# A change to a kernel

A Trainium2 kernel in raw Bass. Each change is traced through the code before it is run; then its result is given, and at the end why.

## The inputs

From the reference program:

~~~python
D_MODEL = 1024
BATCH = 1
SEQ = 256
DEPTH = 2
HEAD_DIM = 64
HEADS_A = 8
HEADS_B = 8
HEADS_C = 8
WIDTH = HEADS_A * HEAD_DIM
N_BRANCH = 3
ROPE_DIM = HEAD_DIM // 4
ROPE_THETA = 500000.0
MOBA_BLOCK = 256
MOBA_TOPK = 3
MOBA_Q_CHUNK = 32
IDX_HEADS = 8
IDX_DIM = 64
DSA_TOPK_MAX = 256
Q_BLOCK = 128
RMS_EPS = 1e-6
SECTION_SIZES = (
    WIDTH, WIDTH, WIDTH, WIDTH,
    WIDTH, WIDTH, WIDTH, WIDTH,
    WIDTH, WIDTH, WIDTH, WIDTH,
    IDX_HEADS * IDX_DIM, IDX_DIM, IDX_HEADS,
    HEADS_C,
    N_BRANCH * D_MODEL,
)
D_IN = sum(SECTION_SIZES)
SPLIT_POINTS = tuple(int(v) for v in np.cumsum(SECTION_SIZES)[:-1])
GRID_W = 64
CTX_LEN = 256
N_FOURIER_GROUPS = 4
FOURIER_GROUP_DIM = D_MODEL // 8
FOURIER_WIDTH = N_FOURIER_GROUPS * FOURIER_GROUP_DIM
N_SGU_HEADS = 4
SGU_HEAD_DIM = D_MODEL // 8
SGU_WIDTH = N_SGU_HEADS * SGU_HEAD_DIM
CHUNK = 128
EVEN_IN_WIDTH = FOURIER_WIDTH + 2 * SGU_WIDTH
EVEN_OUT_WIDTH = FOURIER_WIDTH + SGU_WIDTH
NA_HEADS = 16
def setup_inputs(seed=0):
    out = dict(first_inputs(seed))
    for name, value in second_inputs(seed + 1).items():
        if name != "x":
            out[name + "_2"] = value
    return out
def setup_inputs(seed=0):
    import zlib
    import numpy as np
    out = dict(_drawn_inputs(seed))
    spreads = {}
    factors = {'norm_gain': 3.842,
     'even_b_s_2': 3.418,
     'odd_q_g_2': 8.0,
     'odd_k_g_2': 8.0,
     'odd_rpb_2': 38.052,
     'ffn_conv_b_2': 8.0}
    for name, (base, spread) in spreads.items():
        noise = np.random.default_rng([zlib.crc32(name.encode()), seed]).standard_normal(out[name].shape)
        drawn = base * np.exp(spread * noise) if base else spread * noise
        out[name] = __import__('jax').numpy.asarray(drawn.astype(out[name].dtype))
    for name, factor in factors.items():
        out[name] = (out[name] * factor).astype(out[name].dtype)
    return out
~~~

## The kernel

This version passes the check below. Parts that the changes do not touch are left out, as marked.

~~~python
from contextlib import ExitStack
import numpy as np
import concourse.bass as bass
from concourse import mybir
F32 = mybir.dt.float32
F32R = mybir.dt.float32r
ALU = mybir.AluOpType
ACT = mybir.ActivationFunctionType
AX = mybir.AxisListType
P = 128
D = 1024
KC = D // P
SEQ = 256
CTX = 256
DEPTH = 2
# ... lines 16 to 28 left out
TOPK = 64
DMA_SCRATCH = 16 * 1024
SBUF_BYTES = 224 * 1024
SLOTS = 4
UNIT = 2048
# ... lines 34 to 47 stand in the diff
_n = 0
for _name, _count in (("norm_gain", 16), ("final_gain", 8), ("norm1", 16), ("norm2", 16), ("conv_w", 132),
                      ("conv_b", 44), ("c", 8), ("c_ctx", 8), ("q_g", 1), ("k_g", 1), ("pad", 6), ("ada_b", 96)):
    ROWS[_name] = _n
    _n += _count
VROWS = 384
assert _n <= VROWS
def constants():
    t = {}
    i = np.arange(P)
    t["ident"] = np.eye(P, dtype=np.float32)
    inv = np.power(np.float32(500000.0), -np.arange(0, 16, 2, dtype=np.float32) / np.float32(16))
    ang = np.arange(SEQ, dtype=np.float32)[:, None] * inv[None, :].astype(np.float32)
    cos, sin = np.cos(ang.astype(np.float32)), np.sin(ang.astype(np.float32))
    rc, rs = np.ones((P, SEQ), np.float32), np.zeros((P, SEQ), np.float32)
# ... lines 63 to 106 left out
        self.layer = 0
    def step(self, *names):
        self.count[self.part] += 1
        for name in names:
            self.names[(self.part, name)] = self.count[self.part]
        return 1
# ... lines 113 to 130 left out
    def at(self, name, before=False):
        if before and self.part == "layer":
            return self.layer * self.total("layer") + (self.total("start") + self.known.get(("layer", name), 0))
        for part in (self.part, "layer", "start"):
            if (part, name) in self.known and not (before and part == "end"):
                return self.value(part, self.known[(part, name)])
        assert not self.known, name
        return 1
# ... lines 139 to 154 left out
BATCHES = [(x, qt, hg) for x in "iabc" for qt in range(2) for hg in range(2)]
TURNS = {2 * k + 6: k for k in range(4, len(BATCHES))}
TURN_AT = {k: (6, 11) if k in (7, 15) else (3, 9) for k in TURNS.values()}
def layer_order():
    order, ada = [], [0]
# ... lines 160 to 163 left out
    for n, (kind, i) in enumerate(layer_units()):
        order.append(("unit", kind, i))
        if n in ADA_AT:
# ... lines 167 to 174 left out
        if n >= 4 and n % 2 == 0:
            if k < len(BATCHES):
                order.append(("scores", k))
            if 4 <= k - 1 < len(BATCHES):
                order.append(("values", k - 1))
# ... lines 180 to 185 stand in the diff
            order += [("small turn",), ("h", 0), ("log f",), ("rope", "ki")]
        if n == 3:
            order.append(("csum",))
        if n in (3, 5):
            order.append(("rope", {3: "qa", 5: "ka"}[n]))
# ... lines 191 to 218 left out
UNITS = [(kind, i) for what, *rest in ORDER if what == "unit" for kind, i in [rest]]
# ... lines 220 to 234 left out
    order = [("final root",), ("second root",)]
# ... lines 236 to 240 left out
        order.extend((what, NORM[kind], c, s) for c in chunks for what in ("squares", "sums"))
# ... lines 242 to 385 left out
def program(nc, ins, out, known):
    with ExitStack() as ctx:
        at = [DMA_SCRATCH]
        def sb(name, shape, dt=F32, offset=None):
            size = 4 * int(np.prod(shape[1:]))
            if offset is None:
                offset = at[0]
                at[0] += (size + 31) // 32 * 32
            return nc.alloc_sbuf_tensor_at(name, shape, dt, offset=offset)
        def bank(name, shape):
            return ctx.enter_context(nc.psum_tensor(name, shape, F32))
        def sem(name):
            return ctx.enter_context(nc.semaphore(name))
# ... lines 399 to 401 left out
        ada_raw = sb("ada_raw", [P, UNIT])
        ident = sb("ident", [P, P])
        ones = sb("ones", [P, P])
        vec = sb("vec", [P, VROWS])
        mod = sb("mod", [P, DEPTH, 48, 2])
# ... lines 407 to 422 left out
        qk = [sb(f"qk{s}", [P, 8, SEQ]) for s in range(2)]
# ... lines 424 to 432 left out
        probs = [sb(f"probs{s}", [P, 4, SEQ]) for s in range(2)]
# ... lines 434 to 454 left out
        add_parts = sb("add_parts", [P, 2 * PACK])
        s_cols = sb("s_cols", [P, KC, S_AT + 32])
        token_rstd1 = sb("token_rstd1", [P, 2])
        fbias = sb("fbias", [P, DEPTH, 8])
        fbias_now = sb("fbias_now", [P, 8])
        w_f = sb("w_f", [P, 2, 16])
        f_abs = sb("f_abs", [P, 2, 8])
        f_min = sb("f_min", [P, 2, 8])
        f_log = sb("f_log", [P, 2, 8])
        csum_q = sb("csum_q", [P, 2, 8])
        negmax = sb("negmax", [P, 2, 4])
# ... lines 466 to 475 stand in the diff
        c_t_at = at[0]
        c_t = sb("c_t", [P, KC, CTX])
        root_at = at[0]
        m_root = sb("m_root", [P, 512])
        m_rstd = sb("m_rstd", [P, 512])
# ... lines 481 to 484 left out
        assert h2_hi_at % 512 == 448
# ... lines 486 to 528 left out
        out_sb = sb("out_sb", [P, 2, D], offset=h2_at)
        c_in = sb("c_in", [P, 2, D], offset=f_hi_at)
        c_n = sb("c_n", [P, 2, D], offset=f_hi_at + 8192)
        last_sq = sb("last_sq", [P, 8, SEQ], offset=f_lo_at)
        y_sq = sb("y_sq", [P, 2, 2, SEQ], offset=f_lo_at + 8192)
        used2 = max(used2, area + 16384)
        late_raw = (ada_raw, sb("late_raw", [P, UNIT], offset=h2_at))
        s_row = sb("s_row", [P, 2, D], offset=h2_at + 8192)
# ... lines 537 to 542 stand in the diff
        banks_g = bank("banks_g", [P, BANKS, 512])
        bank_g = [banks_g[:, i, :] for i in range(BANKS)]
        bank_s = bank("bank_s", [P, 4, SEQ])
        bank_t = bank("bank_t", [P, 4, P])
        bank_o = bank("bank_o", [P, 512])
        bank_m = bank("bank_m", [P, 512])
# ... lines 549 to 554 stand in the diff
        x_loaded = [sem(f"x_loaded{n}") for n in range(2)]
        half_loaded, half_lo = sem("half_loaded"), sem("half_lo")
        consts_loaded, rope_loaded = sem("consts_loaded"), sem("rope_loaded")
        small_loaded = sem("small_loaded")
        stored = sem("stored")
        ctx_loaded = [sem(f"ctx_loaded{t}") for t in range(2)]
        end_loaded = sem("end_loaded")
        ctx_ready, ctx_turned, ctx_h, ctx_split = (sem(n) for n in ("ctx_ready", "ctx_turned", "ctx_h", "ctx_split"))
        ctx_high = sem("ctx_high")
        odd_loaded = sem("odd_loaded")
        bias_loaded = [sem(f"bias_loaded{n}") for n in range(3)]
        dve_start = sem("dve_start")
        x_gained, x_squared, first_lo = sem("x_gained"), sem("x_squared"), sem("first_lo")
        sp_passed, dve_passed, pe_passed = sem("sp_passed"), sem("dve_passed"), sem("pe_passed")
        pe_, act_, dve_, pool_ = (Steps(known.get(n)) for n in ("pe", "act", "dve", "pool"))
        every = (pe_, act_, dve_, pool_)
        def enter(part, layer=0):
# ... lines 572 to 590 left out
        FINISH = ((0, 4), (4, 7), (7, KC))
        def finish_bank(n, t):
            flat = [bank_s[:, 2 * t_:2 * t_ + 2, :].rearrange("p a b -> p (a b)") for t_ in range(2)]
            flat += [bank_o[:, :], bank_t[:, :, :].rearrange("p a b -> p (a b)")]
            c0, c1 = FINISH[n]
# ... lines 596 to 620 left out
        def _(sp):
# ... lines 622 to 624 left out
            sp.dma_start(vec_in, ins["vectors"].rearrange("(a p) f -> p a f", p=P)).then_inc(vec_loaded, 16)
# ... lines 626 to 629 left out
            for layer in range(DEPTH):
# ... lines 631 to 634 left out
                for u, (kind, i) in enumerate(UNITS):
                    before = (u - SLOTS) % len(UNITS)
                    if layer or u >= SLOTS:
                        sp.wait_ge(pe_steps, pe_.at(f"unit{before}", before=u < SLOTS))
                        sp.sem_inc(sp_passed, 1)
# ... lines 640 to 645 left out
                    else:
                        dst = slot.rearrange("p (c n) -> p c n", c=KC)
                        if kind == "out":
                            src = ins["w_out"][layer:layer + 1].rearrange("l (c p) n -> (l p) c n", p=P)[
# ... lines 650 to 653 left out
                            src = columns(Q_IDX0 + i * 256, 256)
                        else:
                            section = "abc".index(kind[1]) * 4 + "qkvg".index(kind[0])
                            src = columns(section * WIDTH + i * 256, 256)
                    if (layer, u) == (0, 0):
# ... lines 659 to 664 stand in the diff
                            sp.wait_ge(pe_steps, pe_.at("values15"))
                        sp.dma_start(c_in[:, t, :], ins["ctx"][0, t * P:t * P + P, :]).then_inc(ctx_loaded[t], 16)
                    if u == (1 if layer else 2):
                        if layer:
                            sp.wait_ge(pe_steps, pe_.at("small", before=True))
                        sp.dma_start(w_small[:, :, :], columns(K_IDX0, 80)).then_inc(small_loaded, 16)
                    if (layer, u) == (0, 2):
                        for dst, src in ((rope[:, :, :], ins["rope"]), (pick[:, :], ins["pick"]),
                                         (fbias[:, :, :].rearrange("p l h -> p (l h)"),
                                          ins["forget_bias"].rearrange("(o l) h -> o (l h)", o=1
                                                                       ).to_broadcast([P, DEPTH * 8]))):
                            sp.dma_start(dst, src).then_inc(rope_loaded, 16)
                    if (layer, u) == (0, 3):
                        for dst, src in ((upto[:, :, :], ins["upto"]), (causal[:, :, :], ins["causal"]),
                                         (add_parts[:, :], ins["add_parts"])):
# ... lines 680 to 687 stand in the diff
            enter("end")
            for u, (kind, i) in enumerate(END_UNITS):
                if u >= SLOTS:
                    sp.wait_ge(pe_steps, pe_.at(f"unit{u - SLOTS}"))
                else:
                    sp.wait_ge(pe_steps, pe_.at(f"unit{len(UNITS) + u - SLOTS}", before=True))
                if u in LATE_LOAD:
# ... lines 695 to 701 stand in the diff
                                     ).then_inc(s_loaded, 16)
                    elif n > 1:
                        sp.wait_ge(dve_steps, dve_.at(f"late ada{LATE[n - 2]}"))
                    sp.dma_start(late_raw[n % 2][:, :].rearrange("p (m k) -> p m k", m=2),
                                 ins["ada_t"][256 * t:256 * t + 256, :].rearrange("(m p) k -> p m k", p=P)
# ... lines 707 to 709 left out
                if kind in ("up0", "up1"):
                    src = ins["w_up"][int(kind[2])].rearrange("(c p) (g n) -> p c g n", p=P, g=2)
                    for gv in range(2):
                        sp.dma_start(slot.rearrange("p (c g n) -> p c g n", c=KC, g=2)[:, :, gv, :],
# ... lines 714 to 720 left out
                else:
                    dst = slot.rearrange("p (c n) -> p c n", c=KC)
                    name, c0 = {"f": ("even_in", 0), "u": ("even_in", 512), "vs": ("even_in", 1024),
# ... lines 724 to 726 left out
                sp.dma_start(dst, src).then_inc(raw_loaded[u % SLOTS], 16)
                if u == 2:
                    sp.dma_start(w_s[:, :, :], ins["w_s"].rearrange("g p q -> p g q")).then_inc(end_loaded, 16)
# ... lines 730 to 732 left out
                    sp.dma_start(dft_c[:, :], ins["dft_c"]).then_inc(end_loaded, 16)
                    sp.dma_start(dft_t[:, :, :, :], ins["dft_t"]).then_inc(end_loaded, 16)
            for n, (c0, c1) in enumerate(FINISH):
                cols = slice(c0 * P, c1 * P)
                sp.wait_ge(act_steps, act_.at(f"out{n}"))
                sp.dma_start(out.rearrange("o (t p) f -> p (o t) f", p=P)[:, :, cols], out_sb[:, :, cols]
                             ).then_inc(stored, 16)
            sp.wait_ge(stored, 16 * len(FINISH))
        @block.tensor
        def _(pe):
            enter("start")
            pe.sem_inc(pe_steps, pe_.total("layer") or 1)
# ... lines 745 to 752 left out
            last.then_inc(pe_steps, pe_.step("vec turned"))
# ... lines 754 to 763 left out
            def sum_squares(layer):
                if layer == 0:
                    pe.wait_ge(act_steps, act_.at("vec"))
# ... lines 767 to 769 left out
                pe.wait_ge(dve_steps, dve_.at("gated15", before=True))
# ... lines 771 to 777 left out
            def turn(k, kt):
                pe.wait_ge(dve_steps, dve_.at(f"probs{k}"))
                if (k, kt) == (4, 0):
                    pe.wait_ge(act_steps, act_.at(f"turned15 {BATCHES[15][1]}", before=True))
# ... lines 782 to 790 left out
            for layer in range(DEPTH):
# ... lines 792 to 795 left out
                for what, *arg in ORDER:
                    if what == "unit":
# ... lines 798 to 812 left out
                        for j in range(2 if kind == "branch" else 1):
# ... lines 814 to 819 left out
                            else:
                                pe.wait_ge(act_steps, act_.at(f"empty{b3}", before=k < BANKS))
# ... lines 822 to 860 left out
                    elif what == "ada":
# ... lines 862 to 864 left out
                        pe.wait_ge(ada_loaded, layer * (16 * PACK) + 16 * (i + 1))
                        pe.sem_inc(pe_passed, 1)
                        k = JOBS[("ada", i, 0)]
                        b3 = (k - BANKS) % len(JOBS)
                        if evacuator(JOB_AT[b3][0]) == "dve":
                            pe.wait_ge(dve_steps, dve_.at(f"empty{b3}", before=k < BANKS))
                        else:
                            pe.wait_ge(act_steps, act_.at(f"empty{b3}", before=k < BANKS))
# ... lines 873 to 879 left out
                        last.then_inc(pe_steps, pe_.step(f"ada{i}"))
                    elif what == "ctx turn" and layer == DEPTH - 1:
                        b, = arg
                        if b == 0:
                            pe.wait_ge(ctx_ready, 8)
                            pe.wait_ge(dve_steps, dve_.at("masked15"))
                            pe.wait_ge(act_steps, act_.at(f"turned15 {BATCHES[15][1]}"))
                            pe.wait_ge(dve_steps, dve_.at("mod now"))
# ... lines 888 to 892 left out
                    elif what == "ada turn":
                        i, = arg
                        pe.wait_ge(pool_steps, pool_.at(f"ada sum{PACK * (i + 1) - 1}"))
                        if i == 0:
                            pe.wait_ge(consts_loaded, 16 * CONSTS)
                            pe.wait_ge(dve_steps, dve_.at("mod now", before=True))
# ... lines 899 to 905 left out
                        last.then_inc(pe_steps, pe_.step(f"ada turn{i}"))
# ... lines 907 to 916 left out
                    elif what == "small":
                        pe.wait_ge(dve_steps, dve_.at("small lo"))
                        pe.wait_ge(dve_steps, dve_.at("mod now", before=True))
# ... lines 920 to 1091 left out
            def finish(n):
                c0, c1 = FINISH[n]
# ... lines 1094 to 1403 left out
        def _(act):
            enter("start")
            act.sem_inc(act_steps, act_.total("layer") or 1)
            act.dma_start(ident[:, :], ins["ident"]).then_inc(vec_loaded, 16)
# ... lines 1408 to 1412 left out
            act.wait_ge(pe_steps, pe_.at("vec turned"))
            nc.scalar.activation(vec[:, :].rearrange("p (a b) -> p a b", a=3), bank_t[:, 0:3, :], ACT.Copy
                                 ).then_inc(act_steps, act_.step("vec"))
# ... lines 1416 to 1442 left out
            for layer in range(DEPTH):
                enter("layer", layer)
                act_.again()
                def high(u):
# ... lines 1447 to 1450 left out
                    act.wait_ge(pe_steps, pe_.at(f"unit{(u - SLOTS) % len(UNITS)}", before=AHEAD <= u < SLOTS))
# ... lines 1452 to 1458 left out
                for what, *arg in ORDER:
                    if what == "unit":
# ... lines 1461 to 1463 left out
                        if u + AHEAD < len(UNITS):
                            high(u + AHEAD)
                        if u in TURNS and BATCHES[TURNS[u]][1]:
                            turned_out(TURNS[u], 1)
                        for j in range(2 if kind == "branch" else 1):
# ... lines 1469 to 1474 stand in the diff
                                    act.wait_ge(pe_steps, pe_.at("scores3" if kind == "qb" else "scores7"))
                                c = (0 if kind[0] == "q" else 4) + 2 * i
                                dst = qk[SETS[kind[1]]][:, c:c + 2, :]
                            elif kind[0] == "v":
                                dst = v[SETS[kind[1]]][:, :, i * 256:i * 256 + 256]
# ... lines 1480 to 1505 left out
                    elif what == "ada":
                        i, = arg
                        act.wait_ge(pe_steps, pe_.at(f"ada{i}"))
                        dst = ada_row[:, :]
                        if i == 0:
                            act.wait_ge(pe_steps, pe_.at("ada turn0", before=True))
                            dst = ada_sum[:, :]
                        elif i != 1:
                            act.wait_ge(pool_steps, pool_.at(f"ada sum{i - 1}"))
# ... lines 1515 to 1520 stand in the diff
                        if layer < DEPTH - 1:
                            squares(i)
                        else:
                            nc.scalar.activation(last_sq[:, 2 * i:2 * i + 2, :], x_t[:, 2 * i:2 * i + 2, :], ACT.Square
# ... lines 1525 to 1527 left out
                    elif what == "x gain":
                        i, = arg
                        act.wait_ge(dve_steps, dve_.at(f"empty{JOBS[('out', i, 0)]}"))
                        if layer == DEPTH - 1 and i >= 2:
                            act.wait_ge(x_squared, 2 * i + 1)
                        for c in (2 * i, 2 * i + 1):
                            if layer < DEPTH - 1:
# ... lines 1535 to 1546 left out
                    elif what == "ctx prep" and layer == DEPTH - 1:
                        i, = arg
                        if i == 0:
                            act.wait_ge(dve_steps, dve_.at("gated15"))
                            for t in range(2):
                                act.wait_ge(ctx_loaded[t], 16)
                                nc.scalar.activation(c_n[:, t, :], c_in[:, t, :], ACT.Square,
                                                     accum_out=token_root[:, 2 + t:3 + t]).then_inc(ctx_ready, 1)
# ... lines 1555 to 1563 left out
                    elif what == "sumsq":
# ... lines 1565 to 1568 left out
                        nc.scalar.activation(token_root1[:, :], bank_o[:, SUM_COL:SUM_COL + 2] if layer else
                                             token_root1[:, :], ACT.Sqrt,
                                             scale=1.0 / D, bias=eps[:, 0:1]).then_inc(act_steps, act_.step("root"))
                        act.wait_ge(small_loaded, layer * 16 + 16)
                        act.wait_ge(pe_steps, pe_.at("small", before=True))
                        act.wait_ge(pool_steps, pool_.at(f"ada sum{PACK - 1}", before=True))
# ... lines 1575 to 1580 left out
                    elif what == "h":
# ... lines 1582 to 1584 left out
                        if half == 0:
                            act.wait_ge(pe_steps, pe_.at(f"unit{len(UNITS) - 1}", before=True))
                        nc.scalar.activation(h_hi[:, c, :], h[:, c, :], ACT.Copy
                                             ).then_inc(act_steps, act_.step(f"h hi{half}"))
                    elif what == "small":
                        act.wait_ge(pe_steps, pe_.at("small"))
                        act.wait_ge(dve_steps, dve_.at("picked", before=True))
# ... lines 1592 to 1609 left out
                    elif what == "scores":
# ... lines 1611 to 1620 left out
                        else:
                            act.wait_ge(dve_steps, dve_.at(f"negmax{k}"))
                            for s in range(4):
                                last = nc.scalar.activation(pb[:, s, 0:nk], pb[:, s, 0:nk], ACT.Exp,
                                                            bias=negmax[:, k % 2, s:s + 1],
                                                            accum_out=rowsum[:, k % 2, s:s + 1])
# ... lines 1627 to 1643 left out
            def high(u):
                n = size(END_UNITS[u][0])
                act.wait_ge(raw_loaded[u % SLOTS], end_value[u])
                act.wait_ge(pe_steps, pe_.at(f"unit{len(UNITS) - SLOTS + u if u < SLOTS else u - SLOTS}",
                                             before=u < SLOTS))
# ... lines 1649 to 1676 left out
            for what, *arg in END:
# ... lines 1678 to 1694 left out
                elif what == "x norm":
                    c, = arg
                    act.wait_ge(dve_steps, dve_.at(f"x norm{c}"))
                    nc.scalar.activation(h2_hi[:, c, 0:SEQ], h2[:, c, 0:SEQ], ACT.Identity,
                                         bias=mod[:, 0, mod_col(0) + c, 0:1]).then_inc(act_steps, act_.step(f"x hi2 {c}"))
# ... lines 1700 to 1782 left out
                elif what == "norm sum":
                    tag, s_ = arg
                    two = slice(2 * s_, 2 * s_ + 2)
                    if tag == "01":
                        act.wait_ge(dve_steps, dve_.at("mod now", before=True))
# ... lines 1788 to 1903 left out
                elif what == "finish":
                    n, = arg
                    c0, c1 = FINISH[n]
# ... lines 1907 to 1917 left out
        def _(pool):
            enter("start")
            pool.sem_inc(pool_steps, pool_.total("layer") or 1)
# ... lines 1921 to 1925 left out
            for layer in range(DEPTH):
                enter("layer", layer)
                pool_.again()
                before = "rope r"
                for what, *arg in ORDER:
# ... lines 1931 to 1951 left out
                    before = "rope " + x
# ... lines 1953 to 1970 left out
        def _(dve):
            enter("start")
            dve.sem_inc(dve_steps, dve_.total("layer") or 1)
# ... lines 1974 to 1979 left out
            def add_squares(i, n):
# ... lines 1981 to 1983 left out
                nc.vector.tensor_tensor(to, to, qk[0][:, 2 * i:2 * i + 2, :], ALU.add).then_inc(x_squared, 1)
# ... lines 1985 to 2013 left out
            for layer in range(DEPTH):
# ... lines 2015 to 2027 left out
                def normalize(k):
# ... lines 2029 to 2034 left out
                    nc.vector.tensor_tensor(pb, pb, rowinv[:, :].rearrange("p (s o) -> p s o", o=1).to_broadcast(
                        [P, 4, nk]), ALU.mult).then_inc(dve_steps, dve_.step(f"probs{k}"))
                u = 0
                pending = None
                for what, *arg in ORDER:
                    if what == "unit":
# ... lines 2041 to 2046 left out
                        for j in range(2 if kind == "branch" else 1):
# ... lines 2048 to 2052 left out
                            if kind == "branch":
# ... lines 2054 to 2059 left out
                                nc.vector.scalar_tensor_tensor(dst, gt, 1.0, gb, ALU.add, ALU.mult).then_inc(
                                    dve_steps, dve_.step("y", *([] if n else [f"empty{k}"])))
                                if n:
                                    own()
                                    nc.vector.tensor_tensor(h[:, c:c + 2, :], h[:, c:c + 2, :], branch_y[:, :, :],
                                                            ALU.add).then_inc(dve_steps, dve_.step(f"empty{k}"))
                            elif kind == "out":
                                own()
                                nc.vector.tensor_tensor(x_t[:, 2 * i:2 * i + 2, :], gb, x_t[:, 2 * i:2 * i + 2, :],
                                                        ALU.add).then_inc(dve_steps, dve_.step(f"empty{k}"))
                            else:
                                gg = g[SETS[kind[1]]][:, 2 * i:2 * i + 2, :]
                                dve.wait_ge(act_steps, act_.at(f"tanh{k}"))
                                nc.vector.scalar_tensor_tensor(gg, gg, 1.0, gb, ALU.add, ALU.mult).then_inc(
# ... lines 2074 to 2098 left out
                    elif what == "ctx prep" and layer == DEPTH - 1 and arg[0] == 1:
# ... lines 2100 to 2102 left out
                        nc.vector.scalar_tensor_tensor(
                            m_gain[:, :, :], mod[:, 0, mod_col(1):mod_col(1) + KC, :], 1.0,
                            vec[:, n:n + KC].rearrange("p (c o) -> p c o", o=1).to_broadcast([P, KC, 2]),
                            ALU.add, ALU.mult).then_inc(ctx_ready, 1)
# ... lines 2107 to 2144 left out
                    elif what == "small turn":
# ... lines 2146 to 2150 left out
                        for t in range(2):
# ... lines 2152 to 2154 left out
                            nc.vector.scalar_tensor_tensor(w_f[:, t, 8:16], wf[:, t, 8:16], token_rstd1[:, t:t + 1],
                                                           fbias_now[:, :], ALU.mult, ALU.add).then_inc(
# ... lines 2157 to 2194 left out
                    elif what == "scores":
# ... lines 2196 to 2199 left out
                        if x == "i":
                            dve.wait_ge(act_steps, act_.at(f"relu{k}"))
                            for s in range(4):
# ... lines 2203 to 2207 left out
                                else:
                                    nc.vector.scalar_tensor_tensor(isc[:, 0:nk], pb[:, s, 0:nk], w_f[:, qt, hh:hh + 1],
                                                                   isc[:, 0:nk], ALU.mult, ALU.add).then_inc(
                                        dve_steps, dve_.step(f"index{k}"))
                            if hg == 1:
                                own()
                                nc.vector.scalar_tensor_tensor(work[:, 0:nk], causal[:, qt, 0:nk], FILL / NEG,
                                                               isc[:, 0:nk], ALU.mult, ALU.add).then_inc(
                                    dve_steps, dve_.step("ranked"))
                        else:
# ... lines 2218 to 2220 left out
                            nc.vector.scalar_tensor_tensor(pb[:, :, 0:nk], bank_s[:, :, 0:nk], SCALE, mask,
                                                           ALU.mult, ALU.add).then_inc(dve_steps,
# ... lines 2223 to 2243 left out
                    elif what == "topk":
# ... lines 2245 to 2254 left out
                        if r == 3:
# ... lines 2256 to 2259 left out
                            nc.vector.scalar_tensor_tensor(picked[:, qt, 0:nk], work[:, 0:nk], -NEG,
                                                           causal[:, qt, 0:nk], ALU.mult, ALU.add).then_inc(
                                dve_steps, dve_.step("picked"))
                    elif what == "values":
                        k, = arg
                        x, qt, hg = BATCHES[k]
# ... lines 2266 to 2272 left out
                    elif what == "o low":
                        k, = arg
                        x, qt, hg = BATCHES[k]
                        t = slice(qt * P, qt * P + P)
                        dve.wait_ge(act_steps, act_.at(f"o hi{k}"))
                        c = 4 * "abc".index(x) + 2 * hg
# ... lines 2279 to 2284 stand in the diff
                        of = slice(2 * PACK * layer, 2 * PACK * (layer + 1))
                        bias_ = vec[:, ROWS["ada_b"] + 2 * PACK * layer:ROWS["ada_b"] + 2 * PACK * (layer + 1)]
                        nc.vector.tensor_tensor(
                            mod[:, :, :, :].rearrange("p l c s -> p (l c) s")[:, of, :].rearrange(
                                "p (u m) s -> p m u s", m=2),
                            bank_m[:, ADA_COL:ADA_COL + 4 * PACK].rearrange("p (m u s) -> p m u s", m=2, s=2),
                            bias_.rearrange("p (u m o) -> p m u o", m=2, o=1).to_broadcast([P, 2, PACK, 2]),
                            ALU.add).then_inc(dve_steps, dve_.step("mod now"))
# ... lines 2293 to 2302 left out
            def gain_all(tag):
# ... lines 2304 to 2307 left out
                nc.vector.scalar_tensor_tensor(
                    m_gain[:, :, 0:ns], mod[:, ly, mod_col(3 * w + 1):mod_col(3 * w + 1) + KC, 0:ns], 1.0,
                    vec[:, col:col + KC].rearrange("p (c o) -> p c o", o=1).to_broadcast([P, KC, ns]),
                    ALU.add, ALU.mult).then_inc(dve_steps, dve_.step("m gain"))
# ... lines 2312 to 2349 left out
            for what, *arg in END:
                if what in ("ahead", "ahead lo"):
                    low(END_U[tuple(arg)])
                elif what == "late ada":
# ... lines 2354 to 2356 left out
                    if n == 0:
                        dve.wait_ge(act_steps, act_.at("s row"))
                    w = late_raw[n % 2][:, :].rearrange("p (m k) -> p m k", m=2)
                    for s_ in range(2 if t < 8 else 1):
                        for m in range(2):
                            own()
                            nc.vector.scalar_tensor_tensor(late_all[:, :], w[:, m, :], 1.0, s_row[:, s_, :], ALU.mult,
                                                           ALU.mult, accum_out=late_sum[:, s_, 2 * t + m:2 * t + m + 1]
                                                           ).then_inc(dve_steps, dve_.step(f"late ada{t}"))
                elif what == "late mod":
# ... lines 2367 to 2370 left out
                    nc.vector.tensor_tensor(mod[:, 1, of, 0], late_sum[:, 0, of], vec[:, b0 + 24 * n:b0 + 24 * n + 24],
                                            ALU.add).then_inc(dve_steps, dve_.step(f"late mod{n}"))
# ... lines 2373 to 2377 left out
                elif what == "part" and arg[0] != "vs":
# ... lines 2379 to 2382 left out
                    for m in range(2 if kind == "eo" else 1):
# ... lines 2384 to 2386 left out
                        nc.vector.scalar_tensor_tensor(xs, end_bank(k)[:, m * SEQ:m * SEQ + SEQ], gate, xs,
                                                       ALU.mult, ALU.add).then_inc(dve_steps, dve_.step(f"empty{k}"))
# ... lines 2389 to 2410 left out
                elif what == "x split":
                    c, = arg
                    dve.wait_ge(act_steps, act_.at(f"x hi2 {c}"))
                    nc.vector.scalar_tensor_tensor(h2_lo[:, c, 0:SEQ], h2[:, c, 0:SEQ],
                                                   mod[:, 0, mod_col(0) + c, 0:1], h2_hi[:, c, 0:SEQ].bitcast(F32),
                                                   ALU.add, ALU.subtract).then_inc(dve_steps, dve_.step(f"x split{c}"))
# ... lines 2417 to 2422 left out
                elif what == "unit":
# ... lines 2424 to 2435 left out
                    if up:
# ... lines 2437 to 2440 left out
                        for tap, to, of in ((0, slice(1, SEQ), slice(0, SEQ - 1)), (2, slice(0, SEQ - 1), slice(1, SEQ))):
                            own()
                            nc.vector.scalar_tensor_tensor(cv[:, :, to], gb[:, :, of], conv_col(ly, tap, i),
                                                           cv[:, :, to], ALU.mult, ALU.add).then_inc(
# ... lines 2445 to 2449 left out
                    for j in range(end_jobs(kind, i)):
# ... lines 2451 to 2465 left out
                        for m, s_, src in todo:
                            xs = x_streams[s_][:, m, :]
                            nc.vector.scalar_tensor_tensor(xs, src, mod[:, ly, part + m, s_:s_ + 1], xs,
                                                           ALU.mult, ALU.add).then_inc(dve_steps,
# ... lines 2470 to 2474 left out
                elif what == "sums":
# ... lines 2476 to 2479 left out
                    if c:
                        own()
                        t = slice(s_ * SEQ, s_ * SEQ + SEQ)
                        nc.vector.tensor_tensor(h2[:, 0, t], h2[:, 0, t], h2[:, c, t], ALU.add).then_inc(
# ... lines 2484 to 2490 left out
                elif what == "chunk":
# ... lines 2492 to 2502 left out
                    else:
                        nc.vector.scalar_tensor_tensor(h2_lo[:, c, t], h2[:, c, t], shift, h2_hi[:, c, t].bitcast(F32),
                                                       ALU.add, ALU.subtract).then_inc(
# ... lines 2506 to 2516 left out
                elif what == "v norm":
# ... lines 2518 to 2521 left out
                    nc.vector.tensor_reduce(v_sum[:, :], v_sq[:, :, :].rearrange("p t (g c) -> p (t g) c", g=4), AX.X,
                                            ALU.add).then_inc(dve_steps, dve_.step("v sum"))
# ... lines 2524 to 2561 left out
                elif what == "qk spread":
                    x, half = arg
                    nt = SEQ if x == "q" else 512
                    for c in range(4 * half, 4 * half + 4):
# ... lines 2566 to 2569 left out
                        nc.vector.scalar_tensor_tensor(dst, dst, vec[:, n:n + 1], src, ALU.mult, ALU.mult).then_inc(
                            dve_steps, dve_.step(f"normed{x}{c}"))
                elif what == "near scores":
# ... lines 2573 to 2578 left out
                    nc.vector.tensor_tensor(sbk[:, :, 0:SEQ], sbk[:, :, 0:SEQ], backwards(bt), ALU.add).then_inc(
# ... lines 2580 to 2601 left out
def vectors(inputs):
    parts = [inputs["norm_gain"], inputs["final_gain"], inputs["norm1_g_2"], inputs["norm2_g_2"],
             inputs["ffn_conv_w_2"], inputs["ffn_conv_b_2"], inputs["c_2"], inputs["c_ctx_2"],
             inputs["odd_q_g_2"], inputs["odd_q_g_2"], inputs["odd_k_g_2"], inputs["odd_k_g_2"],
             np.zeros(6 * P, np.float32), inputs["ada_b_2"]]
    flat = np.concatenate([np.asarray(a).reshape(-1) for a in parts])
    return np.concatenate([flat, np.zeros(VROWS * P - flat.size, np.float32)]).reshape(VROWS, P)
def kernel(**inputs):
    import concourse.bacc as bacc
    from concourse.bass_utils import run_bass_kernel_spmd as run
    arrays = {name: np.ascontiguousarray(inputs[key]) for name, key in (
        ("x", "x"), ("w_in", "w_in"), ("w_branch", "w_branch"), ("w_out", "w_out"), ("forget_bias", "forget_bias"),
        ("ada_w", "ada_w_2"), ("ctx", "ctx_2"), ("w_up", "ffn_w_up_2"), ("w_down", "ffn_w_down_2"))}
    for name, key in (("even_in", "even_w_in_2"), ("even_out", "even_w_out_2"), ("w_s", "even_w_s_2"),
                      ("b_s", "even_b_s_2"), ("qkv", "odd_w_qkv_2"), ("odd_out", "odd_w_o_2")):
        arrays[name] = np.ascontiguousarray(inputs[key][0])
# ... lines 2618 to 2623 stand in the diff
    def build(known):
        nc = bacc.Bacc("TRN2", target_bir_lowering=False, num_devices=1)
        ins = {n: nc.dram_tensor(n, a.shape, mybir.dt.from_np(a.dtype), kind="ExternalInput").ap()
               for n, a in arrays.items()}
        out = nc.dram_tensor("out", (1, SEQ, D), F32, kind="ExternalOutput").ap()
        return nc, program(nc, ins, out, known)
    nc, known = build({})
    nc, again = build(known)
    assert known == again
    r = run(nc, [arrays], core_ids=[0])
    return r.results[0]["out"]
~~~

## The check

Each version is built for the chip and then run in the instruction-level simulator with its race detector on. The run must end, and the outputs must be finite and agree with the reference within bounds. A version can fail by a data race, a semaphore race, a deadlock, NaN or inf, wrong values, a read of memory that it has not written, or a refusal by the build. The simulator fills memory that was never written with NaN and refuses most reads of bytes that still belong to an earlier tile.

## Change 1, to the kernel above

~~~diff
--- before.py
+++ after.py
@@ -34,14 +34,16 @@
 BANKS = 3
 ADA_COL = 256
 SUM_COL = 384
-ADA_AT = (2, 4, 6, 8, 10, 12, 14, 16, 18, 20, 22, 28)
+ADA_AT = (2, 4, 6, 8, 10, 12, 14, 16, 18, 20)
 PACK = len(ADA_AT)
 MOD_UNITS = 24
+ROW_UNITS = MOD_UNITS // DEPTH - PACK
+ROWS_AT = {38: (0,), 39: (1, 2), 40: (3, 4, 5), 41: (6,), 42: (7,)}
 LATE_AT = {("up0", 3 + n): 8 + n for n in range(8)}
 LATE_AT.update({("down0", n): 16 + n // 2 if n % 2 else n // 2 for n in range(8)})
 LATE_AT.update({("up0", 11 + n): 20 + n // 2 if n % 2 else 4 + n // 2 for n in range(8)})
 LATE = tuple(LATE_AT.values())
-assert sorted(LATE) == list(range(MOD_UNITS)) and DEPTH * PACK == MOD_UNITS
+assert sorted(LATE) == list(range(MOD_UNITS))
 S_AT = 2 * (PACK - 1)
 AHEAD = 2
 ROWS = {}
@@ -180,6 +182,9 @@
         if n >= 5 and n % 2 == 1:
             if 4 <= k - 1 < len(BATCHES):
                 order.append(("o low", k - 1))
+        if n == 36:
+            order.append(("row s",))
+        order.extend(("row", p) for p in ROWS_AT.get(n, ()))
         if n == 1:
             order += [("spread",), ("small",), ("rope", "qi")]
         if n == 2:
@@ -466,10 +471,11 @@
         rowsum = sb("rowsum", [P, 2, 4])
         rowinv = sb("rowinv", [P, 4])
         top8 = sb("top8", [P, 8])
-        at[0] += 448
+        at[0] += 448 + 224
         s_f = sb("s_f", [P, 2, KC])
         token_r = sb("token_r", [P, 2, 4])
         fg_gain = sb("fg_gain", [P, KC])
+        row_sum = sb("row_sum", [P, 2, 2 * ROW_UNITS])
         kept = at[0]
         used1 = at[0]
         at[0] = base
@@ -537,6 +543,9 @@
         late_all = sb("late_all", [P, D], offset=area + 8192)
         late_sum = sb("late_sum", [P, 2, 48], offset=area + 12288)
         assert used2 <= kept - 128, (used2, kept)
+        s_rows = qk[1][:, :, :].rearrange("p c t -> p (c t)").rearrange("p (s k) -> p s k", s=2)
+        row_all = probs[1][:, :, :].rearrange("p c t -> p (c t)")
+        row_raw = (ada_raw[:, :], qk[0][:, :, :].rearrange("p c t -> p (c t)"))
         x_in = h[:, :, :].rearrange("p c t -> p (c t)").rearrange("p (t f) -> p t f", t=2)
         vec_in = qk[0][:, 0:2, :].rearrange("p a b -> p (a b)")[:, 0:VROWS].rearrange("p (a b) -> p a b", a=3)
         assert used1 <= SBUF_BYTES, used1
@@ -549,6 +558,7 @@
         pe_steps, act_steps, dve_steps, pool_steps = (sem(f"{n}_steps") for n in ("pe", "act", "dve", "pool"))
         raw_loaded = [sem(f"raw_loaded{s}") for s in range(SLOTS)]
         ada_loaded = sem("ada_loaded")
+        row_loaded, s_rows_loaded = sem("row_loaded"), sem("s_rows_loaded")
         late_loaded = (sem("late_loaded0"), sem("late_loaded1"))
         s_loaded = sem("s_loaded")
         vec_loaded = sem("vec_loaded")
@@ -659,6 +669,21 @@
                         sp.dma_start(dst[:, 0:KC // 2, :], src[:, 0:KC // 2, :]).then_inc(half_loaded, 16)
                         dst, src = dst[:, KC // 2:KC, :], src[:, KC // 2:KC, :]
                     sp.dma_start(dst, src).then_inc(raw_loaded[u % SLOTS], 16)
+                    for r, at_u in enumerate((24, 39)):
+                        if u == at_u:
+                            if r:
+                                sp.wait_ge(pe_steps, pe_.at("scores15"))
+                            else:
+                                sp.wait_ge(pe_steps, pe_.at(f"ada{PACK - 1}"))
+                            row0 = 256 * (ROW_UNITS * layer + r)
+                            sp.dma_start(row_raw[r].rearrange("p (m k) -> p m k", m=2),
+                                         ins["ada_rows"][row0:row0 + 256, :].rearrange("(m p) k -> p m k", p=P)
+                                         ).then_inc(row_loaded, 16)
+                    if u == 31:
+                        sp.wait_ge(pe_steps, pe_.at("scores11"))
+                        c_row = ins["vectors"][ROWS["c"]:ROWS["c"] + 16, :].rearrange("(o a) p -> o (a p)", o=1)
+                        sp.dma_start(s_rows.rearrange("p s k -> p (s k)"), c_row.to_broadcast([P, 2 * D])
+                                     ).then_inc(s_rows_loaded, 16)
                     if u in (40, 41) and layer == DEPTH - 1:
                         t = u - 40
                         if t == 0:
@@ -680,8 +705,11 @@
                             sp.dma_start(dst, src).then_inc(consts_loaded, 16)
                     for n, slot_n in enumerate(ADA_AT):
                         if u == (3 if (layer, n) == (0, 0) else min(slot_n + 2, len(UNITS) - 1)):
-                            if layer or n:
-                                sp.wait_ge(pe_steps, pe_.at(f"ada{(n - 1) % PACK}", before=n == 0))
+                            if n:
+                                sp.wait_ge(pe_steps, pe_.at(f"ada{n - 1}"))
+                                sp.sem_inc(sp_passed, 1)
+                            elif layer:
+                                sp.wait_ge(dve_steps, dve_.at(f"row {4 * ROW_UNITS - 1}", before=True))
                                 sp.sem_inc(sp_passed, 1)
                             sp.dma_start(ada_raw[:, :].rearrange("p (c n) -> p c n", c=KC),
                                          ada_columns(*divmod(layer * PACK + n, MOD_UNITS))).then_inc(ada_loaded, 16)
@@ -695,7 +723,7 @@
                     t = LATE_LOAD[u]
                     n = LATE.index(t)
                     if n == 0:
-                        sp.wait_ge(pe_steps, pe_.at(f"ada{PACK - 1}", before=True))
+                        sp.wait_ge(dve_steps, dve_.at(f"row {4 * ROW_UNITS - 1}", before=True))
                         sp.wait_ge(dve_steps, dve_.at(f"h2 lo011 {KC - 1}"))
                         c_row = ins["vectors"][ROWS["c"]:ROWS["c"] + 16, :].rearrange("(o a) p -> o (a p)", o=1)
                         sp.dma_start(s_row[:, :, :].rearrange("p s k -> p (s k)"), c_row.to_broadcast([P, 2 * D])
@@ -1469,6 +1497,8 @@
                             k = JOBS[(kind, i, j)]
                             gb = bank_g[k % BANKS][:, :].rearrange("p (m t) -> p m t", m=2)
                             if kind == "qi":
+                                if i == 0:
+                                    act.wait_ge(dve_steps, dve_.at(f"row {4 * ROW_UNITS - 1}", before=True))
                                 dst = qk[1][:, 2 * i:2 * i + 2, :]
                             elif kind[0] == "q" or kind[0] == "k":
                                 if i == 0 and kind in ("qb", "qc"):
@@ -1515,6 +1545,9 @@
                         k = JOBS[("ada", i, 0)]
                         nc.scalar.activation(dst, bank_g[k % BANKS][:, 0:256], ACT.Copy
                                              ).then_inc(act_steps, act_.step(f"empty{k}", f"ada row{i}"))
+                    elif what == "row s":
+                        act.wait_ge(s_rows_loaded, 16 * (layer + 1))
+                        nc.scalar.activation(s_rows, s_rows, ACT.Silu).then_inc(act_steps, act_.step("row s"))
                     elif what == "squares":
                         i, = arg
                         act.wait_ge(dve_steps, dve_.at(f"empty{JOBS[('out', i, 0)]}"))
@@ -2279,6 +2312,27 @@
                         nc.vector.tensor_tensor(o_lo[:, c:c + 2, t], o_gated[:, k % 2, :, :],
                                                 o_hi[:, c:c + 2, t].bitcast(F32), ALU.subtract
                                                 ).then_inc(dve_steps, dve_.step(f"o lo{k}"))
+                    elif what == "row":
+                        p_, = arg
+                        r, m, s_ = p_ // 4, p_ % 4 // 2, p_ % 2
+                        if p_ == 0:
+                            dve.wait_ge(act_steps, act_.at("row s"))
+                            dve.wait_ge(pe_steps, pe_.at(f"turn15 {BATCHES[15][1]}"))
+                        if p_ % 4 == 0:
+                            dve.wait_ge(row_loaded, 16 * (ROW_UNITS * layer + r + 1))
+                        w = row_raw[r].rearrange("p (m k) -> p m k", m=2)
+                        own()
+                        nc.vector.scalar_tensor_tensor(row_all, w[:, m, :], 1.0, s_rows[:, s_, :], ALU.mult,
+                                                       ALU.mult, accum_out=row_sum[:, s_, 2 * r + m:2 * r + m + 1]
+                                                       ).then_inc(dve_steps, dve_.step(f"row {p_}"))
+                        if p_ == 4 * ROW_UNITS - 1:
+                            c0 = 2 * PACK * DEPTH + 2 * ROW_UNITS * layer
+                            bias_ = vec[:, ROWS["ada_b"] + c0:ROWS["ada_b"] + c0 + 2 * ROW_UNITS]
+                            own()
+                            nc.vector.tensor_tensor(
+                                mod[:, 0, c0:c0 + 2 * ROW_UNITS, :].rearrange("p c s -> p s c"), row_sum[:, :, :],
+                                bias_.rearrange("p (o c) -> p o c", o=1).to_broadcast([P, 2, 2 * ROW_UNITS]), ALU.add
+                            ).then_inc(dve_steps, dve_.step("row mod"))
                     elif what == "ada turn":
                         i, = arg
                         dve.wait_ge(pe_steps, pe_.at(f"ada turn{i}"))
@@ -2618,6 +2672,7 @@
     rpb = np.asarray(inputs["odd_rpb_2"])[0, :, ::-1, ::-1]
     rows = np.stack([rpb[:, 4 + r:8 + r, :] for r in range(4)])
     arrays["rpb"] = np.concatenate([np.zeros(48, np.float32), rows.reshape(-1), np.zeros(64, np.float32)])
+    arrays["ada_rows"] = np.ascontiguousarray(np.asarray(inputs["ada_w_2"])[0].T[256 * DEPTH * PACK:])
     arrays["ada_t"] = np.ascontiguousarray(np.asarray(inputs["ada_w_2"])[1].T)
     arrays["vectors"] = vectors(inputs)
     arrays.update(constants())
~~~

### Trace

1. Hunks in order.
   - Constants: `ADA_AT` drops 22 and 28, so `PACK` goes from 12 to 10. `ROW_UNITS` = 24//2 - 10 = 2, `S_AT` goes from 22 to 18, and `ROWS_AT` places eight row products after units 38 to 42.
   - Order: `("row s",)` comes after unit 36, and the rows as listed.
   - SBUF: the gap grows by 224 bytes and `row_sum` [P,2,4] is added. The views are `s_rows` on qk[1], `row_all` on probs[1], and `row_raw` on (`ada_raw`, qk[0]).
   - Semaphores: `row_loaded` and `s_rows_loaded`.
   - SP: row DMAs at u = 24 and 39, the c row at u = 31, and new waits before the ada loads and the late load.
   - ACT: a wait before `qi` 0, and a Silu over `s_rows`.
   - DVE: eight products, then `row mod`.
   - Host: the `ada_rows` array.

2. Do the indices cover all modulation columns? Packed units are 0..9 in layer 0 and 10..19 in layer 1, giving columns 0..39. The row part has `c0 = 40 + 4 * layer`, width 4, giving 40..43 and then 44..47. `ada_rows` starts at row 256*20 = 5120 of 6144, so it holds 1024 rows. `row0` is 0, 256, 512, 768, and each load takes 256 rows, so the last ends at 1024. Product p = 5 has r = 1, m = 0, s = 1 and goes to `row_sum[:, 1, 2]`. Every one of the eight cells is written once before `row mod`. The view `p c s -> p s c` is [P,2,4] and matches both inputs. The arithmetic is sound.

3. Operand shapes and legality. `w[:, m, :]` is 1024 wide, `s_rows[:, s_, :]` is 1024, and `row_all` is 4*256 = 1024. All lie in SBUF on all partitions, and the form repeats the `late ada` product. `c_row` is 16 rows of 128 = 2048 values, c first and c_ctx second, which fits `s_rows`. Nothing illegal appears.

4. Is qk[1] free at u = 31? The ACT line waits `scores3` for `qb` and `scores7` for `qc`. So b follows the index heads in qk[1], and c follows a in qk[0]. Batches 8 to 11 are b, and SP waits for `scores11` before the c row load. Silu waits `s_rows_loaded` at 16 and 32. In layer 1 the next writer is `qi`, and ACT first waits for `row 7` with `before=True`. At layer 0 that wait is covered by the initial `sem_inc` of a whole layer total. This hand-over is closed.

5. Is probs[1] free at unit 38? Batch 15 is ("c", 1, 1) and uses probs[1]. Its last reader shown is the PE turn, and DVE waits `turn15 1` before row 0. The next writer is ACT in layer 1, after its `row 7` wait at `qi` 0. That is ordered.

6. `ada_raw`: the row load at u = 24 waits `ada9`, which PE reaches after unit 20, and ada load 9 was issued at u = 22. In layer 1, ada load 0 waits for `row 7` of layer 0. The late load waits the same name for layer 1. Readers of the row data finish first in both cases. No wait cycle shows, since SP at u = 24 has already waited for unit 20.

7. qk[0] at u = 39: SP waits `scores15`, the last reader of c. In layer 0 the squares reuse qk[0] only after the `out` evacuation on DVE, whose count lies above `row 7`. The bytes are protected.

8. Now the counts on `row_loaded`. SP issues:
   - `r = 0` at u = 24, +16;
   - `r = 1` at u = 39, +16.

   DVE waits `16 * (ROW_UNITS * layer + r + 1)`: 16 before row 0 and 32 before row 4 in layer 0, then 48 and 64 in layer 1. Can the second DMA's increments meet the wait for 16? Between the two issues SP waits only on PE steps: the slot waits for units up to 35, `scores11`, and `scores15`. None of these PE instructions reads `ada_raw` after the row load. DVE's first reader of that load is row 0, after unit 38, and SP never waits for it before u = 39.

9. Could DVE pass its wait for 16 before the second issue on every schedule? SP reaches u = 39 once unit 35 and `scores15` are done. DVE takes row 0 only after its unit 38 work. Nothing orders the second issue after DVE's wait, and SP normally runs ahead. The two DMAs use different destinations, so no wait for their bytes orders the second issue after DVE's wait.

10. Does the queue order them? Both go out from SP. The Trainium skill's DMA page says completion is not FIFO per issuing engine. It adds that two in-flight DMAs sharing one semaphore let a wait for 16 pass on a mixture of engine increments. Example for two loads in flight together: 15 engines finish the first, one engine finishes the second, and the count is 16 with a share of the first still old. The elapsed time of fifteen units alone gives no ordering edge.

11. Do other semaphores in the kernel show the same shape? `ada_loaded` has a wait on `ada{n - 1}` between loads, and PE waited for that load itself. `ctx_loaded`, `x_loaded`, `bias_loaded` and `late_loaded` are split into several semaphores. Here `row_loaded` is single and has no consumer edge between r = 0 and r = 1. Across layers the pair is ordered, because SP waits `row 7` at the layer 1 ada load. `s_rows_loaded` gets one load per layer, and ACT consumes it before the DVE rows that SP waits for. Only the pair inside a layer is left without a consumer edge.

12. Remaining places. Two fewer ada jobs change `len(JOBS)`, and `(k - BANKS) % len(JOBS)` names the earlier user of a bank only if that length is a multiple of 3. The unit and job lists are left out, so a wrong bank hand-over at the layer edge cannot be established. The space total and the `h2_hi_at` alignment also rest on unseen lines.

13. Weighing. Columns, shapes and buffer hand-overs hold as printed. The open point is the DVE wait of 16 on `row_loaded`, which the load at u = 24 and the load at u = 39 both increment. Values would probably still be right in simulated time, so the expected report is about the semaphore. The bank rotation is a lesser, unproved risk. The forecast is a semaphore race.

Verdict before the run: it fails with a semaphore race (chance of passing: 13 in 100).

### Result

The version was refused by the build.

~~~text
AssertionError: 
  line 233, in <module>: assert len(JOBS) % BANKS == 0
~~~

## Trying a fix

Step 12 found this fault: `assert len(JOBS) % BANKS == 0` is the bank rotation it left open. `BANKS` is 3 and each packed unit has one job, `JOBS[("ada", i, 0)]`, so a `PACK` falling from 12 to 10 removes two. `PACK` must fall by three; step 9's semaphore is split too.

~~~diff
--- before.py
+++ after.py
@@ -35,9 +35,9 @@
 ADA_COL = 256
 SUM_COL = 384
-ADA_AT = (2, 4, 6, 8, 10, 12, 14, 16, 18, 20)
+ADA_AT = (2, 4, 6, 8, 10, 12, 14, 16, 18)
 PACK = len(ADA_AT)
 MOD_UNITS = 24
 ROW_UNITS = MOD_UNITS // DEPTH - PACK
-ROWS_AT = {38: (0,), 39: (1, 2), 40: (3, 4, 5), 41: (6,), 42: (7,)}
+ROWS_AT = {38: (0, 1, 2, 3), 39: (4, 5), 40: (6, 7), 41: (8, 9), 42: (10, 11)}
 LATE_AT = {("up0", 3 + n): 8 + n for n in range(8)}
 LATE_AT.update({("down0", n): 16 + n // 2 if n % 2 else n // 2 for n in range(8)})
@@ -543,8 +543,9 @@
         late_all = sb("late_all", [P, D], offset=area + 8192)
         late_sum = sb("late_sum", [P, 2, 48], offset=area + 12288)
-        assert used2 <= kept - 128, (used2, kept)
+        assert used2 <= kept - 192, (used2, kept)
         s_rows = qk[1][:, :, :].rearrange("p c t -> p (c t)").rearrange("p (s k) -> p s k", s=2)
         row_all = probs[1][:, :, :].rearrange("p c t -> p (c t)")
-        row_raw = (ada_raw[:, :], qk[0][:, :, :].rearrange("p c t -> p (c t)"))
+        row_raw = (ada_raw[:, :], qk[0][:, :, :].rearrange("p c t -> p (c t)"), ada_raw[:, :])
+        assert len(row_raw) == ROW_UNITS
         x_in = h[:, :, :].rearrange("p c t -> p (c t)").rearrange("p (t f) -> p t f", t=2)
         vec_in = qk[0][:, 0:2, :].rearrange("p a b -> p (a b)")[:, 0:VROWS].rearrange("p (a b) -> p a b", a=3)
@@ -559,5 +560,6 @@
         raw_loaded = [sem(f"raw_loaded{s}") for s in range(SLOTS)]
         ada_loaded = sem("ada_loaded")
-        row_loaded, s_rows_loaded = sem("row_loaded"), sem("s_rows_loaded")
+        row_loaded = [sem(f"row_loaded{r}") for r in range(ROW_UNITS)]
+        s_rows_loaded = sem("s_rows_loaded")
         late_loaded = (sem("late_loaded0"), sem("late_loaded1"))
         s_loaded = sem("s_loaded")
@@ -670,7 +672,9 @@
                         dst, src = dst[:, KC // 2:KC, :], src[:, KC // 2:KC, :]
                     sp.dma_start(dst, src).then_inc(raw_loaded[u % SLOTS], 16)
-                    for r, at_u in enumerate((24, 39)):
+                    for r, at_u in enumerate((24, 39, 42)):
                         if u == at_u:
-                            if r:
+                            if r == 2:
+                                sp.wait_ge(dve_steps, dve_.at("row 3"))
+                            elif r == 1:
                                 sp.wait_ge(pe_steps, pe_.at("scores15"))
                             else:
@@ -679,5 +683,5 @@
                             sp.dma_start(row_raw[r].rearrange("p (m k) -> p m k", m=2),
                                          ins["ada_rows"][row0:row0 + 256, :].rearrange("(m p) k -> p m k", p=P)
-                                         ).then_inc(row_loaded, 16)
+                                         ).then_inc(row_loaded[r], 16)
                     if u == 31:
                         sp.wait_ge(pe_steps, pe_.at("scores11"))
@@ -2320,5 +2324,5 @@
                             dve.wait_ge(pe_steps, pe_.at(f"turn15 {BATCHES[15][1]}"))
                         if p_ % 4 == 0:
-                            dve.wait_ge(row_loaded, 16 * (ROW_UNITS * layer + r + 1))
+                            dve.wait_ge(row_loaded[r], 16 * (layer + 1))
                         w = row_raw[r].rearrange("p (m k) -> p m k", m=2)
                         own()
~~~

Three jobs fewer than the version that passed restore a multiple of 3. Columns 36 to 47 now come from two layers of three row units. The third load reuses `ada_raw` after `row 3`, and each load has its own semaphore. `s_cols` loses 192 bytes against a gap of 224, so `s_f` stays clear if the left-out sizes do not depend on `PACK`. Remaining risks are overlays with the context buffers in layer 1 and uses of `mod` on left-out lines. Chance of passing: 62 in 100.

The patched version passed the check.

The run confirms the bank count and the schedule of twelve products in simulation, not on a chip. The patch cures the fault for the check. It gives up one more packed unit in each layer, and the third row load cannot overlap rows 0 to 3, which share `ada_raw`. The split semaphore and the tighter `used2` bound were not tested alone. "`PACK` must fall by three" is too strong: a fall of 6 also leaves remainder 0.

## Why change 1 failed

Banks are picked by `bank_g[k % BANKS]`, and `k` restarts in each layer. The wait for job 0 names the layer's last job but two, which used bank 0 only if the job count is divisible by the number of banks. The original kernel met the same assertion with 12 packed entries. The row products add no job, because they run on DVE out of SBUF.

On a chip. The build refuses this version, so no program exists and nothing reaches a chip.

The trace in hindsight. Step 12 reached the place and left it, saying that a wrong handover "cannot be established". The absolute length was not needed: the passing kernel relied on the same modulo, so only the change in the number of jobs counted. Step 13 then called this "a lesser, unproved risk" behind a possible race.

The build refused the version, so this run did not reach the race forecast in steps 8 to 11. The patched version gives each row load its own semaphore, so its pass does not show whether the detector would have reported the shared one. The Trainium skill's DMA page asks for one semaphore per in-flight slot.

Step 7 closed qk[0] by asserting that the `out` evacuation's count "lies above `row 7`" without quoting a line that shows it.

To carry over. When a change adds or removes jobs in a rotation that restarts each layer and names the earlier user by `(k - BANKS) % len(JOBS)`, compute the change in job count modulo the number of banks. The passing version fixes the starting remainder even when the list itself is not printed.
